# A change to a kernel

A Trainium2 kernel in raw Bass. Each change is traced through the code before it is run; then its result is given, and at the end why.

## The inputs

From the reference program:

~~~python
D_MODEL = 1024
BATCH = 1
SEQ = 256
DEPTH = 2
HEAD_DIM = 64
ROT_DIM = HEAD_DIM // 4
ROPE_THETA = 500000.0
Q_BLOCK = 128
NEG = -1e30
EPS = 1e-6
NSA_HEADS = 8
NSA_GROUPS = 2
NSA_REP = NSA_HEADS // NSA_GROUPS
CMP_LEN = 32
CMP_STRIDE = 16
CMP_HIDDEN = 256
SEL_LEN = 64
SEL_BLOCKS = 16
WINDOW = 512
DSA_HEADS = 8
IDX_HEADS = 8
IDX_DIM = 64
DSA_TOPK = 256
PEER_HEADS = 8
PEER_QDIM = 256
N_KEYS = 128
N_EXPERTS = N_KEYS * N_KEYS
PEER_HALF_TOPK = 16
PEER_TOPK = 16
PEER_TOKEN_BLOCK = 128
PLE_DIM = 256
MIX_A = NSA_HEADS * HEAD_DIM
MIX_B = DSA_HEADS * HEAD_DIM
IN_SIZES = (
    MIX_A,
    6 * NSA_GROUPS * HEAD_DIM,
    3 * NSA_HEADS,
    MIX_B,
    2 * HEAD_DIM,
    IDX_HEADS * IDX_DIM,
    IDX_DIM,
    IDX_HEADS,
    2 * D_MODEL,
)
IN_COLS = sum(IN_SIZES)
kernel_name = 'hybrid_nsa_dsa_peer_ple'
_drawn_inputs = setup_inputs
def setup_inputs(seed: int = 0) -> dict:
    key = jax.random.key(seed)
    ks = jax.random.split(key, 24)
    f32 = jnp.float32
    L = DEPTH
    def nrm(k, shape, scale):
        return jax.random.normal(k, shape, f32) * scale
    def gain(k, shape):
        return 1.0 + 0.05 * jax.random.normal(k, shape, f32)
    offset = jax.random.randint(ks[2], (BATCH, 1), 0, 1024, dtype=jnp.int32)
    positions = offset + jnp.arange(SEQ, dtype=jnp.int32)[None, :]
    return {
        'x': nrm(ks[0], (BATCH, SEQ, D_MODEL), 1.0),
        'p': nrm(ks[1], (DEPTH, BATCH, SEQ, PLE_DIM), 1.0),
        'positions': positions,
        'attn_norm': gain(ks[3], (L, D_MODEL)),
        'w_in': nrm(ks[4], (L, D_MODEL, IN_COLS), D_MODEL ** -0.5),
        'nsa_qk_gain': gain(ks[5], (L, 4, HEAD_DIM)),
        'cmp_pos': nrm(ks[6], (L, 2, CMP_LEN, HEAD_DIM), 0.1),
        'cmp_w1': nrm(ks[7], (L, 2, CMP_LEN * HEAD_DIM, CMP_HIDDEN), (CMP_LEN * HEAD_DIM) ** -0.5),
        'cmp_w2': nrm(ks[8], (L, 2, CMP_HIDDEN, HEAD_DIM), CMP_HIDDEN ** -0.5),
        'dsa_qk_gain': gain(ks[9], (L, 2, HEAD_DIM)),
        'w_branch_a': nrm(ks[10], (L, MIX_A, D_MODEL), MIX_A ** -0.5),
        'w_branch_b': nrm(ks[11], (L, MIX_B, D_MODEL), MIX_B ** -0.5),
        'w_out': nrm(ks[12], (L, D_MODEL, D_MODEL), 0.5 * D_MODEL ** -0.5),
        'ffn_norm': gain(ks[13], (L, D_MODEL)),
        'peer_wq': nrm(ks[14], (L, D_MODEL, PEER_HEADS * PEER_QDIM), D_MODEL ** -0.5),
        'peer_sub_keys': nrm(ks[15], (L, 2, N_KEYS, PEER_QDIM // 2), (PEER_QDIM // 2) ** -0.5),
        'peer_u': nrm(ks[16], (L, N_EXPERTS, D_MODEL), D_MODEL ** -0.5),
        'peer_v': nrm(ks[17], (L, N_EXPERTS, D_MODEL), PEER_HEADS ** -0.5),
        'ple_w': nrm(ks[18], (L, PLE_DIM, D_MODEL), PLE_DIM ** -0.5),
        'ple_gate_w': nrm(ks[19], (L, D_MODEL, D_MODEL), D_MODEL ** -0.5),
        'ple_norm': gain(ks[20], (L, D_MODEL)),
    }
def setup_inputs(seed=0):
    import zlib
    import numpy as np
    out = dict(_drawn_inputs(seed))
    spreads = {}
    factors = {'nsa_qk_gain': 3.166, 'dsa_qk_gain': 2.887}
    for name, (base, spread) in spreads.items():
        noise = np.random.default_rng([zlib.crc32(name.encode()), seed]).standard_normal(out[name].shape)
        drawn = base * np.exp(spread * noise) if base else spread * noise
        out[name] = jnp.asarray(drawn.astype(out[name].dtype))
    for name, factor in factors.items():
        out[name] = (out[name] * factor).astype(out[name].dtype)
    return out
~~~

## The kernel

This version passes the check below. Parts that the changes do not touch are left out, as marked.

~~~python
from contextlib import ExitStack
import concourse.bass as bass
from concourse import mybir
F32 = mybir.dt.float32
BF16 = mybir.dt.bfloat16
I32 = mybir.dt.int32
U32 = mybir.dt.uint32
ALU = mybir.AluOpType
ACT = mybir.ActivationFunctionType
AX = mybir.AxisListType
P = 128
DEPTH, SEQ, D = 2, 256, 1024
NT = SEQ // P
NK = D // P
HD = 64
HEADS = 8
ROT2 = HD // 8
EPS = 1e-6
NEG = -1e30
GONE = -3e38
SCALE = HD ** -0.5
CMP_STRIDE, CMP_LEN, NCMP = 16, 32, 15
CP = 16
TOPK_ROUNDS = 64 // 8
PICKS = 16
NKEYS = 128
PLE = 256
C_NQ, C_KS, C_KW, C_DQ, C_KB, C_IQ, C_IK = 0, 512, 640, 768, 1280, 1344, 1856
C_VS, C_VW, C_CK, C_CV, C_VB, C_NG, C_IW = 1920, 2048, 2176, 2304, 2432, 2496, 2520
ROW = 2528
ROPE_SLOTS, NORM_SLOTS = 30, 21
ROW_BLOCKS = [(b * 512, min(512, ROW - b * 512)) for b in range((ROW + 511) // 512)]
BLK = 1024
B_ROW = 0
B_GATE = B_ROW + 4 * len(ROW_BLOCKS)
B_W1 = B_GATE + 16
B_BR = B_W1 + 8
B_OUT = B_BR + 8
B_WQ = B_OUT + 8
B_EXP = B_WQ + 16
NCHUNK = 128
B_PLEW = B_EXP + 2 * NCHUNK
B_PLEG = B_PLEW + 2
RING = 4
PAIRS = -(-(B_PLEG + 8) // 2)
PAIRS += -PAIRS % RING
BODY = RING
Q_GA, Q_GF, Q_GAIN, Q_CGAIN = 0, 8, 16, 16 + NORM_SLOTS * HD
Q_POS = Q_CGAIN + HD
Q_W2 = Q_POS + 32
Q_SUB = Q_W2 + 4 * HD
Q_PT = Q_SUB + 2 * NKEYS
Q_PLEN = Q_PT + 2 * SEQ
NPARAM = Q_PLEN + D
T_NQ, T_DQ, T_IQ, T_KS, T_KW, T_KB, T_IK = 0, 4, 8, 12, 14, 16, 17
T_SRC = [c + 128 * j for c in (C_NQ, C_DQ, C_IQ) for j in range(4)]
ITEMS = [(b, t, hf) for b in range(3) for t in range(NT) for hf in range(2)]
def build(nc, x_in, stream, params, positions, inv_freq, out):
    ctx = ExitStack()
    with ctx:
        def sb(name, shape, dt=F32):
            return ctx.enter_context(nc.sbuf_tensor(name, shape, dt))
        layer_sems = []
        def sem(name, cleared=True):
            s = ctx.enter_context(nc.semaphore(name))
            if cleared:
                layer_sems.append(s)
            return s
        ps = ctx.enter_context(nc.psum_tensor("ps", [P, 8, 512], F32))
        x = sb("x", [P, NT, D])
        hT = sb("hT", [P, NK, SEQ])
        ring = sb("ring", [P, RING, 2, BLK])
        par = sb("par", [P, NPARAM])
        ident = sb("ident", [P, P])
        iota = sb("iota", [P, P])
        causal = sb("causal", [P, SEQ])
        cmask = sb("cmask", [P, NT, CP])
        cneg = sb("cneg", [P, NT, CP])
        headmask = sb("headmask", [P, HEADS])
        minus_half = sb("minus_half", [P, NT * NORM_SLOTS])
        zero16 = sb("zero16", [P, 512], BF16)
        cos = sb("cos", [P, NT + 1, ROT2])
        sin = sb("sin", [P, NT + 1, ROT2])
        small = sb("small", [P, 512])
        pickT = sb("pickT", [P, 3, SEQ])
        onehot1 = sb("onehot1", [P, 2, 4, P])
        onehot2 = sb("onehot2", [P, 2, 4, P])
        act = onehot1[:, 0, :, :].rearrange("p a b -> p (a b)").rearrange("p (b t) -> p b t", b=2)
        wgt = onehot1[:, 1, :, :].rearrange("p a b -> p (a b)").rearrange("p (b t) -> p b t", b=2)
        big = sb("big", [P, SEQ * NKEYS])
        G = big[:, :].rearrange("p (t i) -> p t i", t=SEQ)
        used = [0]
        def carve(n, *dims, **kw):
            a = big[:, used[0]:used[0] + n]
            used[0] += n
            assert used[0] <= SEQ * NKEYS
            return a.rearrange(*dims, **kw) if dims else a
        xn = carve(NT * D, "p (t d) -> p t d", t=NT)
        rows = carve(NT * ROW, "p (t c) -> p t c", t=NT)
        tmp = carve(NT * NORM_SLOTS * HD)
        qkT = carve(18 * SEQ, "p (s t) -> p s t", s=18)
        gateT = carve(16 * SEQ, "p (m t) -> p m t", m=16)
        Z = carve(2 * 16 * 2 * CP, "p (v j g n) -> p v j g n", v=2, j=16, g=2)
# ... lines 104 to 114 left out
        kdup = carve(NT * 6 * P, "p (t s c) -> p t s c", t=NT, s=6)
        used[0] = over
        sm = carve(2 * 4 * SEQ, "p (i h s) -> p i h s", i=2, h=4)
        prob = carve(2 * 4 * SEQ, "p (i h s) -> p i h s", i=2, h=4)
        probT = carve(2 * 2 * 512, "p (i b c) -> p i b c", i=2, b=2)
        pc = carve(NT * P, "p (t c) -> p t c", t=NT)
        y = carve(2 * NT * 512, "p (m t c) -> p m t c", m=2, t=NT)
        o_tmp = carve(512)
        peak_attention = used[0]
        used[0] = NT * D
        yT = carve(2 * 4 * SEQ, "p (m k t) -> p m k t", m=2, k=4)
        mergedT = carve(NK * SEQ, "p (k t) -> p k t", k=NK)
        gate_prod = carve(2 * SEQ)
        assert used[0] <= NT * D + NT * ROW + NT * NORM_SLOTS * HD
        used[0] = NT * D
        qPT = carve(16 * SEQ, "p (c t) -> p c t", c=16)
        keyscore = carve(NT * 16 * NKEYS, "p (t c n) -> p t c n", t=NT, c=16)
        keyrest = carve(NT * 16 * NKEYS, "p (t c n) -> p t c n", t=NT, c=16)
        top1 = carve(NT * 16 * PICKS, "p (t c k) -> p t c k", t=NT, c=16)
        idx1 = carve(NT * 16 * PICKS, "p (t c k) -> p t c k", t=NT, c=16)
# ... lines 135 to 141 left out
        expo = carve(NT * 128, "p (t h k) -> p t h k", t=NT, h=HEADS)
        used[0] = NT * D
        pw = carve(NT * D, "p (t d) -> p t d", t=NT)
        gate = carve(NT * D, "p (t d) -> p t d", t=NT)
        junk = carve(D)
        idx1u = idx1.bitcast(U32)
        pos2u = pos2.bitcast(U32)
        whichu = which.bitcast(U32)
        ss = small[:, 0:2]
        rstd = small[:, 2:4]
        psq = small[:, 4:6]
        prstd = small[:, 6:8]
        ms = small[:, 8:50].rearrange("p (t s) -> p t s", t=NT)
        msr = small[:, 50:92].rearrange("p (t s) -> p t s", t=NT)
# ... lines 156 to 170 left out
        def bank(b, lo=0, hi=512):
            return ps[:, b, lo:hi]
# ... lines 173 to 177 left out
        pair_full = [sem(f"pair_full{s}", False) for s in range(RING)]
        pair_free = sem("pair_free", False)
# ... lines 180 to 183 left out
        params_in = sem("params_in")
# ... lines 185 to 235 left out
        hot_ready = sem("hot_ready")
        g_ps = sem("g_ps")
        g_ready = sem("g_ready")
        act_ps = sem("act_ps")
        act_ready = sem("act_ready")
        wgt_ready = sem("wgt_ready")
        wgt_used = sem("wgt_used")
        pw_ps = sem("pw_ps")
        pw_ready = sem("pw_ready")
        pg_ps = sem("pg_ps")
        pg_ready = sem("pg_ready")
        ENGINES = 4
        block = ctx.enter_context(nc.Block())
        @block.sync
        def _(sp):
# ... lines 251 to 253 left out
            for s in range(RING):
                sp.dma_start(ring[:, s, :, :], stream[s]).then_inc(pair_full[s], 16)
            with sp.Fori(1, DEPTH * PAIRS // RING) as turn:
                for s in range(RING):
                    need = sp.snap(turn * RING + (s + 1 - RING))
                    src = sp.snap(turn * RING + s)
                    sp.wait_ge(pair_free, need)
                    sp.dma_start(ring[:, s, :, :],
                                 stream[bass.ds(src, 1)].rearrange("o p b c -> p (o b) c")).then_inc(pair_full[s], 16)
            sp.wait_ge(layer_go, DEPTH)
            sp.dma_start(out.rearrange("o (t p) d -> p (o t) d", p=P), x[:, :, :]).then_inc(out_dma, 16)
            sp.wait_ge(out_dma, 16)
        @block.gpsimd
        def _(g):
# ... lines 268 to 289 left out
            with g.Fori(0, DEPTH) as layer:
# ... lines 291 to 294 left out
                g.drain().then_inc(layer_done, 1)
                g.wait_ge(layer_done, layer * ENGINES + ENGINES)
                g.sem_inc(layer_over, 1)
                for s in layer_sems:
# ... lines 299 to 301 left out
        def _(a):
# ... lines 303 to 307 left out
            def norm_squares():
                for t in range(NT):
                    a.activation(junk, x[:, t, :], ACT.Square, accum_out=ss[:, t:t + 1])
                    a.drain()
                a.drain().then_inc(squares, 1)
            def norm_hT(m, b0, gain):
                for j in range(4):
                    a.wait_ge(xT_ps, 4 * m + j + 1)
                    for k in (2 * j, 2 * j + 1):
                        src = bank(b0 + j, (k % 2) * SEQ, (k % 2 + 1) * SEQ)
                        ins = a.activation(hT[:, k, :], src, ACT.Copy,
                                           scale=1.0 if gain is None else par[:, gain + k:gain + k + 1])
                    ins.then_inc(hT_ready, 1)
            with a.Fori(0, DEPTH) as layer:
                a.dma_start(par[:, :], params[bass.ds(layer, 1)].rearrange("o p c -> p (o c)")).then_inc(params_in, 16)
                norm_squares()
                a.wait_ge(params_in, 16)
                norm_hT(0, 4, Q_GA)
                for n, (c0, w) in enumerate([(c0, w) for c0, w in ROW_BLOCKS for t in range(NT)]):
                    a.wait_ge(row_ps, n + 1)
                    a.activation(rows[:, n % NT, c0:c0 + w], bank(n % 4, 0, w), ACT.Copy).then_inc(row_ready, 1)
                a.drain()
                for t in range(NT):
# ... lines 331 to 340 left out
                a.activation(hidT[:, :, :], bank(2, 0, 64).rearrange("p (f c) -> p f c", f=2),
                             ACT.Gelu_apprx_tanh).then_inc(hid_ready, 1)
                a.wait_ge(cmp_ps, 3)
                for half in range(2):
# ... lines 345 to 348 left out
                for n in range(9):
                    a.wait_ge(qk_ps, n + 1)
                    a.activation(qkT[:, 2 * n:2 * n + 2, :], bank(4 + n % 4).rearrange("p (s t) -> p s t", s=2),
                                 ACT.Copy).then_inc(qk_ready, 1)
                for t in range(NT):
                    keys = (t + 1) * P
# ... lines 355 to 366 left out
                a.activation(relu[:, 0:1, :], bank(6, 0, 256).rearrange("p (h s) -> p h s", h=1),
                             ACT.Copy).then_inc(pcT_ready, 1)
                def exps(i):
                    _, t, _ = ITEMS[i]
                    a.wait_ge(sm_ready, i + 1)
                    if i >= 2:
                        a.wait_ge(pT_ps, i - 1)
                    for h in range(4):
                        ins = a.activation(prob[:, i % 2, h, 0:(t + 1) * P], sm[:, i % 2, h, 0:(t + 1) * P], ACT.Exp,
                                           scale=SCALE, bias=nmax[:, i, h:h + 1], accum_out=sums[:, i, h:h + 1])
                    a.drain().then_inc(prob_ready, 1)
                def copies(i):
                    _, t, _ = ITEMS[i]
                    a.wait_ge(pT_ps, i + 1)
                    if i >= 2:
                        a.wait_ge(o_ps, i - 1)
                    for b in range(t + 1):
                        ins = a.activation(probT[:, i % 2, b, :], bank(4 + b), ACT.Copy)
                    ins.then_inc(pT_ready, 1)
# ... lines 386 to 390 left out
                for n in range(4):
                    a.wait_ge(yT_ps, n + 1)
                    a.activation(yT[:, n // 2, 2 * (n % 2):2 * (n % 2) + 2, :],
                                 bank(n).rearrange("p (k t) -> p k t", k=2), ACT.Copy).then_inc(yT_ready, 1)
                a.wait_ge(xn_ready, 2)
                norm_squares()
                norm_hT(1, 4, Q_GF)
                for n in range(8):
                    a.wait_ge(q_ps, n + 1)
                    a.activation(qPT[:, 2 * n:2 * n + 2, :], bank(n % 2).rearrange("p (c t) -> p c t", c=2),
                                 ACT.Copy).then_inc(q_ready, 1)
                    if n % 2:
                        for t in range(NT):
                            a.wait_ge(ks_ps, (n // 2) * 2 + t + 1)
                            a.activation(keyscore[:, t, 2 * n - 2:2 * n + 2, :],
                                         bank(2 + t).rearrange("p (c n) -> p c n", c=4), ACT.Copy).then_inc(ks_ready, 1)
                a.wait_ge(gexp_in, 1)
                a.activation(expo[:, :, :, :], expo[:, :, :, :], ACT.Exp).then_inc(gexp_out, 1)
                a.wait_ge(pickT_ps, 1)
                a.activation(pickT[:, 0:2, :], bank(6).rearrange("p (v t) -> p v t", v=2), ACT.Copy).then_inc(pickT_ready, 1)
                a.activation(pickT[:, 2, :], bank(7, 0, SEQ), ACT.Copy).then_inc(pickT_ready, 1)
                a.sem_inc(g_ready, 2)
                with a.Fori(0, SEQ // 8) as i:
                    for b in range(2):
                        a.wait_ge(g_ps, i * 2 + (b + 3))
                        a.activation(big[:, bass.ds(i * (8 * P) + b * 4 * P, 4 * P)], bank(4 + b),
                                     ACT.Copy).then_inc(g_ready, 1)
                with a.Fori(0, NCHUNK // 2) as i:
                    for b in range(2):
                        a.wait_ge(act_ps, i * 2 + (b + 1))
                        a.wait_ge(wgt_ready, i * 2 + (b + 1))
                        a.activation(act[:, b, :], bank(4 + b, 0, SEQ), ACT.Gelu_apprx_tanh).then_inc(act_ready, 1)
                a.wait_ge(pw_ps, 1)
                for n in range(4):
                    a.activation(pw[:, n // 2, (n % 2) * 512:(n % 2) * 512 + 512], bank(4 + n), ACT.Copy)
                a.drain()
                for t in range(NT):
                    a.activation(junk, pw[:, t, :], ACT.Square, accum_out=psq[:, t:t + 1])
                    a.drain()
                a.drain().then_inc(pw_ready, 1)
# ... lines 431 to 437 left out
                a.drain().then_inc(layer_done, 1)
                a.wait_ge(layer_go, layer + 1)
        @block.vector
        def _(v):
# ... lines 442 to 470 left out
            v.wait_ge(consts_pool, 1)
            def rsqrt_mean(step, src, n):
                v.tensor_scalar(rms_steps[step], src, 1.0 / n, EPS, ALU.mult, ALU.add).then_inc(rms_in, 1)
                v.wait_ge(rms_out, step + 1)
            def norm_x(m):
                v.wait_ge(squares, m + 1)
                rsqrt_mean((0, 3, 5)[m], ss[:, :], D)
                for t in range(NT):
                    ins = v.tensor_scalar(xn[:, t, :], x[:, t, :], rstd[:, t:t + 1], None, ALU.mult)
                ins.then_inc(xn_ready, 1)
            def rope(lo, hi, c, s, shape):
# ... lines 482 to 495 left out
                v.drain()
                v.tensor_tensor(lo, parts[0], parts[1], ALU.subtract)
                return v.tensor_tensor(hi, parts[2], parts[3], ALU.add)
            with v.Fori(0, DEPTH) as layer:
                norm_x(0)
                v.wait_ge(row_ready, 2 * len(ROW_BLOCKS))
                v.wait_ge(params_in, 16)
                nrows = rows[:, :, 0:NORM_SLOTS * HD]
                nslots = nrows.rearrange("p t (s d) -> p t s d", d=HD)
                tslots = tmp.rearrange("p (t s d) -> p t s d", t=NT, d=HD)
# ... lines 506 to 676 left out
                    v.tensor_tensor(xs, bank(n), xs, ALU.add)
                v.drain().then_inc(xn_ready, 1)
                norm_x(1)
                v.wait_ge(ks_ready, 8)
                both = [(t, c) for t in range(NT) for c in range(16)]
                for t, c in both:
                    v.max(top1[:, t, c, 0:8], keyscore[:, t, c, :])
# ... lines 684 to 750 left out
                with v.Fori(0, SEQ // 8) as i:
                    for b in range(2):
                        v.wait_ge(g_ps, i * 2 + (b + 1))
                        for j in range(4):
                            tok = bass.ds(i * 8 + (4 * b + j), 1)
                            v.tensor_scalar(onehot1[:, b, j, :], iota[:, :], pickT[:, 0, tok], None, ALU.is_equal)
                            ins = v.tensor_scalar(onehot2[:, b, j, :], iota[:, :], pickT[:, 1, tok], pickT[:, 2, tok],
                                                  ALU.is_equal, ALU.mult)
                        ins.then_inc(hot_ready, 1)
                v.wait_ge(g_ready, SEQ // 4 + 2)
                v.sem_inc(wgt_ready, 2)
                with v.Fori(0, NCHUNK // 2) as i:
                    for b in range(2):
                        v.wait_ge(act_ready, i * 2 + (b + 1))
                        v.wait_ge(wgt_used, i * 2 + (b + 1))
                        v.tensor_tensor(wgt[:, b, :], act[:, b, :], G[:, :, bass.ds(i * 2 + b, 1)].squeeze(2),
                                        ALU.mult).then_inc(wgt_ready, 1)
                v.wait_ge(wgt_used, NCHUNK + 2)
                for n in range(4):
                    xs = x[:, n // 2, (n % 2) * 512:(n % 2) * 512 + 512]
                    v.tensor_tensor(xs, bank(n), xs, ALU.add)
                v.drain().then_inc(xn_ready, 1)
                v.wait_ge(pw_ready, 1)
                rsqrt_mean(4, psq[:, :], D)
                norm_x(2)
                for t in range(NT):
                    v.scalar_tensor_tensor(pw[:, t, :], pw[:, t, :], prstd[:, t:t + 1], par[:, Q_PLEN:Q_PLEN + D],
                                           ALU.mult, ALU.mult)
                v.drain()
                v.wait_ge(pg_ready, 4)
                for t in range(NT):
                    v.tensor_tensor(pw[:, t, :], pw[:, t, :], gate[:, t, :], ALU.mult)
                v.drain()
                for t in range(NT):
                    v.tensor_tensor(x[:, t, :], x[:, t, :], pw[:, t, :], ALU.add)
                v.drain().then_inc(layer_done, 1)
                v.wait_ge(layer_go, layer + 1)
        @block.tensor
        def _(pe):
            pe.wait_ge(consts_pool, 1)
            pe.wait_ge(consts_dve, 1)
            with pe.Fori(0, DEPTH) as layer:
                turns = PAIRS // RING * 16
                def block_of(n):
                    return ring[:, (n // 2) % RING, n % 2, :]
                def arrive(n):
                    if n % 2 == 0:
                        p = n // 2
                        pe.wait_ge(pair_full[p % RING], layer * turns + 16 * (p // RING + 1))
                owed = [0]
                def settle(ins):
                    if owed[0]:
                        ins.then_inc(pair_free, owed[0])
                        owed[0] = 0
                def norm_T(m, b0):
                    pe.wait_ge(xn_ready, [1, 3, 5][m])
                    for j in range(4):
                        for k in (2 * j, 2 * j + 1):
                            for t in range(NT):
                                ins = pe.transpose(bank(b0 + j, (k % 2) * SEQ + t * P, (k % 2) * SEQ + t * P + P),
                                                   xn[:, t, k * P:(k + 1) * P], ident[:, :])
                                settle(ins)
                        ins.then_inc(xT_ps, 1)
                    pe.wait_ge(hT_ready, 4 * (m + 1))
                norm_T(0, 4)
                for cb, (c0, w) in enumerate(ROW_BLOCKS):
                    for t in range(NT):
# ... lines 818 to 820 left out
                        for k in range(NK):
# ... lines 822 to 828 left out
                            if t == NT - 1 and k == 3:
                                ins.then_inc(pair_free, 1)
                        owed[0] += t == NT - 1
                        ins.then_inc(row_ps, 1)
# ... lines 833 to 854 left out
                def transposes(n):
                    if n >= 4:
                        pe.wait_ge(qk_ready, n - 3)
                    for s in (2 * n, 2 * n + 1):
                        for t in range(NT):
                            src = rows[:, t, T_SRC[s]:T_SRC[s] + P] if s < T_KS else kdup[:, t, s - T_KS, :]
                            ins = pe.transpose(bank(4 + n % 4, (s % 2) * SEQ + t * P, (s % 2) * SEQ + t * P + P),
                                               src, ident[:, :])
                            settle(ins)
                    ins.then_inc(qk_ps, 1)
                pe.wait_ge(mg_ready, 8)
                pe.wait_ge(z_ready, 1)
                for kv in range(2):
                    for b in range(4):
                        blk = B_W1 + 4 * kv + b
                        arrive(blk)
                    for half in range(2):
                        for j in range(16):
                            wv = block_of(B_W1 + 4 * kv + j // 4).rearrange("p (j c) -> p j c", j=4)
                            ins = pe.matmul(bank(2 + kv, half * 32, half * 32 + 32),
                                            wv[:, j % 4, half * P:(half + 1) * P],
                                            Z[:, kv, j, :, :].rearrange("p g n -> p (g n)"),
                                            start=(j == 0), stop=(j == 15))
                            settle(ins)
                            if half == 1 and j == 7:
                                ins.then_inc(pair_free, 1)
                    owed[0] += 1
                    ins.then_inc(cmp_ps, 1)
# ... lines 883 to 895 left out
                def side(h):
                    return (h % 2) * HD
# ... lines 898 to 923 left out
                for t in range(NT):
                    pe.matmul(bank(t), relu[:, 0, t * P:(t + 1) * P], vcblk[:, :, :].rearrange("p h d -> p (h d)"),
                              start=True, stop=True).then_inc(oc_ps, 1)
                pe.wait_ge(y_added, 1)
                def scores(i):
# ... lines 929 to 941 left out
                def prob_T(i):
                    _, t, _ = ITEMS[i]
                    pe.wait_ge(prob_ready, i + 1)
                    if i >= 1:
                        pe.wait_ge(pT_ready, i)
                    for b in range(t + 1):
                        for j in range(4):
                            ins = pe.transpose(bank(4 + b, j * P, (j + 1) * P), prob[:, i % 2, j, b * P:(b + 1) * P],
                                               ident[:, :])
                    ins.then_inc(pT_ps, 1)
                def outputs(i):
                    b, t, hf = ITEMS[i]
                    pe.wait_ge(pT_ready, i + 1)
                    if i >= 2:
                        pe.wait_ge(y_added, i)
                    for j in range(4):
                        col = (C_VS + (4 * hf + j) // 4 * HD, C_VW + (4 * hf + j) // 4 * HD, C_VB)[b]
                        for kb in range(t + 1):
                            ins = pe.matmul(bank(6 + i % 2, j * HD, (j + 1) * HD),
                                            probT[:, i % 2, kb, j * P:(j + 1) * P], rows[:, kb, col:col + HD],
                                            start=(kb == 0), stop=(kb == t))
                    ins.then_inc(o_ps, 1)
# ... lines 964 to 981 left out
                for m in range(NK):
# ... lines 983 to 995 left out
                    owed[0] += m % 2
                def streamed(blk, b0, left, nk):
                    for k in range(nk):
                        arrive(blk + k)
                        for n in range(4):
                            t = n // 2
                            ins = pe.matmul(bank(b0 + n), left[:, k, t * P:(t + 1) * P],
                                            block_of(blk + k)[:, (n % 2) * 512:(n % 2) * 512 + 512],
                                            start=(k == 0), stop=(k == nk - 1))
                            settle(ins)
                        if k % 2 and k < nk - 1:
                            ins.then_inc(pair_free, 1)
                    owed[0] += 1
                    return ins
                pe.wait_ge(br_ready, NK)
                streamed(B_OUT, 0, mergedT, NK).then_inc(wo_ps, 1)
                norm_T(1, 4)
                sub = par[:, Q_SUB:Q_SUB + 2 * NKEYS].rearrange("p (s n) -> p s n", s=2)
# ... lines 1014 to 1045 left out
                with pe.Fori(0, SEQ // 8) as i:
                    for b in range(2):
                        pe.wait_ge(hot_ready, i * 2 + (b + 1))
                        pe.wait_ge(g_ready, i * 2 + (b + 1))
                        for j in range(4):
                            ins = pe.matmul(bank(4 + b, j * P, (j + 1) * P), onehot2[:, b, j, :], onehot1[:, b, j, :],
                                            start=True, stop=True)
                        ins.then_inc(g_ps, 1)
                for n in range(4):
                    pe.matmul(bank(n), zero16[:, 0:P], zero16[:, :], start=True, stop=False, skip_group_check=True)
                pe.wait_ge(g_ready, SEQ // 4 + 2)
                pe.sem_inc(wgt_used, 2)
                arrive(B_EXP)
                for c in range(2):
                    wv = block_of(B_EXP + c).rearrange("p (k c) -> p k c", k=NK)
                    for k in range(NK):
                        ins = pe.matmul(bank(4 + c, 0, SEQ), wv[:, k, :], hT[:, k, :],
                                        start=(k == 0), stop=(k == NK - 1))
                    ins.then_inc(act_ps, 1)
                def chunk(j, i, first_pair, with_act):
                    slot = (first_pair + j) % RING
                    step = (first_pair + j) // RING
                    c = i * BODY + j
                    pe.wait_ge(pair_full[slot], layer * turns + (i * 16 + 16 * (step + 1)))
                    pe.wait_ge(wgt_ready, c + 3)
                    for n in range(4):
                        t = n // 2
                        ins = pe.matmul(bank(n), wgt[:, j % 2, t * P:(t + 1) * P],
                                        ring[:, slot, 0, (n % 2) * 512:(n % 2) * 512 + 512],
                                        start=False, stop=False, skip_group_check=True)
                        if n == 0:
                            ins.then_inc(pair_free, 1)
                    ins.then_inc(wgt_used, 1)
                    if with_act:
                        wv = ring[:, slot, 1, :].rearrange("p (k c) -> p k c", k=NK)
                        for k in range(NK):
                            ins = pe.matmul(bank(4 + j % 2, 0, SEQ), wv[:, k, :], hT[:, k, :],
                                            start=(k == 0), stop=(k == NK - 1))
                        ins.then_inc(act_ps, 1)
                first_pair = B_EXP // 2 + 1
                with pe.Fori(0, NCHUNK // BODY - 1) as i:
                    for j in range(BODY):
                        chunk(j, i, first_pair, True)
                last = NCHUNK // BODY - 1
                for j in range(BODY - 2):
                    chunk(j, last, first_pair, True)
                p = B_EXP // 2 + NCHUNK - 1
                pe.wait_ge(pair_full[p % RING], layer * turns + 16 * (p // RING + 1))
                for b in range(2):
                    pe.wait_ge(wgt_ready, NCHUNK - 2 + b + 3)
                    for n in range(4):
                        t = n // 2
                        ins = pe.matmul(bank(n), wgt[:, b, t * P:(t + 1) * P],
                                        ring[:, p % RING, b, (n % 2) * 512:(n % 2) * 512 + 512],
                                        start=False, stop=(b == 1), skip_group_check=True)
                        if b == 0 and n == 0:
                            ins.then_inc(pair_free, 1)
                    ins.then_inc(wgt_used, 1)
                owed[0] += 1
                streamed(B_PLEW, 4, par[:, Q_PT:Q_PT + 2 * SEQ].rearrange("p (k t) -> p k t", k=2), 2).then_inc(pw_ps, 1)
                norm_T(2, 0)
                pe.wait_ge(pw_ready, 1)
                streamed(B_PLEG, 4, hT, NK).then_inc(pg_ps, 1)
                for p in range((B_PLEG + 8) // 2, PAIRS):
                    pe.wait_ge(pair_full[p % RING], layer * turns + 16 * (p // RING + 1))
                    owed[0] += 1
                pe.drain().then_inc(pair_free, owed[0])
                pe.drain().then_inc(layer_done, 1)
                pe.wait_ge(layer_go, layer + 1)
def _stream(i):
    import numpy as np
# ... lines 1117 to 1127 left out
        def columns(w):
            return w.reshape(NK, P, -1, P).transpose(2, 1, 0, 3).reshape(-1, P, BLK)
# ... lines 1130 to 1147 left out
    par = np.zeros((DEPTH, P, NPARAM), np.float32)
# ... lines 1149 to 1162 left out
def kernel(**inputs):
# ... lines 1164 to 1177 left out
        "in_positions": posl,
        "in_inv_freq": np.ascontiguousarray(np.broadcast_to(inv, (P, ROT2))),
    }
    nc = bacc.Bacc("TRN2", target_bir_lowering=False, num_devices=1)
    args = [nc.dram_tensor(n, a.shape, mybir.dt.from_np(a.dtype), kind="ExternalInput").ap() for n, a in arrays.items()]
    o = nc.dram_tensor("out_0", (1, SEQ, D), F32, kind="ExternalOutput").ap()
    build(nc, *args, o)
    r = run(nc, [arrays], core_ids=[0])
    return r.results[0]["out_0"]
~~~

## The check

Each version is built for the chip and then run in the instruction-level simulator with its race detector on. The run must end, and the outputs must be finite and agree with the reference within bounds. A version can fail by a data race, a semaphore race, a deadlock, NaN or inf, wrong values, a read of memory that it has not written, or a refusal by the build. The simulator fills memory that was never written with NaN and refuses most reads of bytes that still belong to an earlier tile. The race detector takes semaphore waits and drains, with what follows from them, as order. Queue order serves between TensorE's matmuls and transposes, except in the row-tile case below; on another engine it does not order a compute instruction's write after an earlier compute instruction's read, whatever the distance. It also counts as data races, when nothing orders them, two engines on one PSUM bank and 32-partition quadrant, reads included; two matmuls from different row tiles of one tiling mode into one bank and quadrant; and two Pool instructions in which different Q7 cores both read or both write the same 16 partitions, the cores being counted from each operand's start partition. A wait on an engine's compute instruction covers its earlier compute instructions. Most reads of SBUF or PSUM bytes last written under another tensor's name are refused, padding included.

## Change 1, to the kernel above

~~~diff
--- before.py
+++ after.py
@@ -2,6 +2,7 @@
 import concourse.bass as bass
 from concourse import mybir
 F32 = mybir.dt.float32
+F32R = mybir.dt.float32r
 BF16 = mybir.dt.bfloat16
 I32 = mybir.dt.int32
 U32 = mybir.dt.uint32
@@ -41,15 +42,16 @@
 NCHUNK = 128
 B_PLEW = B_EXP + 2 * NCHUNK
 B_PLEG = B_PLEW + 2
-RING = 4
+RING = 2
 PAIRS = -(-(B_PLEG + 8) // 2)
 PAIRS += -PAIRS % RING
-BODY = RING
+BODY = 2
 Q_GA, Q_GF, Q_GAIN, Q_CGAIN = 0, 8, 16, 16 + NORM_SLOTS * HD
 Q_POS = Q_CGAIN + HD
 Q_W2 = Q_POS + 32
 Q_SUB = Q_W2 + 4 * HD
-Q_PT = Q_SUB + 2 * NKEYS
+Q_END = Q_SUB + 2 * NKEYS
+Q_PT = Q_END
 Q_PLEN = Q_PT + 2 * SEQ
 NPARAM = Q_PLEN + D
 T_NQ, T_DQ, T_IQ, T_KS, T_KW, T_KB, T_IK = 0, 4, 8, 12, 14, 16, 17
@@ -69,8 +71,11 @@
         ps = ctx.enter_context(nc.psum_tensor("ps", [P, 8, 512], F32))
         x = sb("x", [P, NT, D])
         hT = sb("hT", [P, NK, SEQ])
+        hs = sb("hs", [P, 2, NK * SEQ], F32R)
+        split = sb("split", [P, 2, 2, 2, BLK], F32R)
+        wgt = sb("wgt", [P, 2, 2, SEQ], F32R)
         ring = sb("ring", [P, RING, 2, BLK])
-        par = sb("par", [P, NPARAM])
+        pT = sb("pT", [P, 2 * SEQ])
         ident = sb("ident", [P, P])
         iota = sb("iota", [P, P])
         causal = sb("causal", [P, SEQ])
@@ -83,10 +88,10 @@
         sin = sb("sin", [P, NT + 1, ROT2])
         small = sb("small", [P, 512])
         pickT = sb("pickT", [P, 3, SEQ])
-        onehot1 = sb("onehot1", [P, 2, 4, P])
-        onehot2 = sb("onehot2", [P, 2, 4, P])
-        act = onehot1[:, 0, :, :].rearrange("p a b -> p (a b)").rearrange("p (b t) -> p b t", b=2)
-        wgt = onehot1[:, 1, :, :].rearrange("p a b -> p (a b)").rearrange("p (b t) -> p b t", b=2)
+        rest = hT[:, :, :].rearrange("p k t -> p (k t)")
+        onehot1 = rest[:, 0:1024].rearrange("p (b j i) -> p b j i", b=2, j=4)
+        onehot2 = rest[:, 1024:2048].rearrange("p (b j i) -> p b j i", b=2, j=4)
+        act = rest[:, 0:2 * SEQ].rearrange("p (b t) -> p b t", b=2)
         big = sb("big", [P, SEQ * NKEYS])
         G = big[:, :].rearrange("p (t i) -> p t i", t=SEQ)
         used = [0]
@@ -96,6 +101,7 @@
             assert used[0] <= SEQ * NKEYS
             return a.rearrange(*dims, **kw) if dims else a
         xn = carve(NT * D, "p (t d) -> p t d", t=NT)
+        par = carve(Q_END)
         rows = carve(NT * ROW, "p (t c) -> p t c", t=NT)
         tmp = carve(NT * NORM_SLOTS * HD)
         qkT = carve(18 * SEQ, "p (s t) -> p s t", s=18)
@@ -118,15 +124,14 @@
         prob = carve(2 * 4 * SEQ, "p (i h s) -> p i h s", i=2, h=4)
         probT = carve(2 * 2 * 512, "p (i b c) -> p i b c", i=2, b=2)
         pc = carve(NT * P, "p (t c) -> p t c", t=NT)
-        y = carve(2 * NT * 512, "p (m t c) -> p m t c", m=2, t=NT)
+        y = big[:, 0:NT * D].rearrange("p (m t c) -> p m t c", m=2, t=NT)
         o_tmp = carve(512)
-        peak_attention = used[0]
-        used[0] = NT * D
+        used[0] = NT * D + Q_END
         yT = carve(2 * 4 * SEQ, "p (m k t) -> p m k t", m=2, k=4)
         mergedT = carve(NK * SEQ, "p (k t) -> p k t", k=NK)
         gate_prod = carve(2 * SEQ)
-        assert used[0] <= NT * D + NT * ROW + NT * NORM_SLOTS * HD
-        used[0] = NT * D
+        assert used[0] <= NT * D + Q_END + NT * ROW + NT * NORM_SLOTS * HD
+        used[0] = NT * D + Q_END
         qPT = carve(16 * SEQ, "p (c t) -> p c t", c=16)
         keyscore = carve(NT * 16 * NKEYS, "p (t c n) -> p t c n", t=NT, c=16)
         keyrest = carve(NT * 16 * NKEYS, "p (t c n) -> p t c n", t=NT, c=16)
@@ -143,7 +148,8 @@
         used[0] = NT * D
         pw = carve(NT * D, "p (t d) -> p t d", t=NT)
         gate = carve(NT * D, "p (t d) -> p t d", t=NT)
-        junk = carve(D)
+        plen = carve(D)
+        junk = big[:, SEQ * NKEYS - D:SEQ * NKEYS]
         idx1u = idx1.bitcast(U32)
         pos2u = pos2.bitcast(U32)
         whichu = which.bitcast(U32)
@@ -236,6 +242,10 @@
         hot_ready = sem("hot_ready")
         g_ps = sem("g_ps")
         g_ready = sem("g_ready")
+        hs_ready = sem("hs_ready")
+        hi_ready = sem("hi_ready")
+        lo_ready = sem("lo_ready")
+        plen_in = sem("plen_in")
         act_ps = sem("act_ps")
         act_ready = sem("act_ready")
         wgt_ready = sem("wgt_ready")
@@ -319,9 +329,11 @@
                                            scale=1.0 if gain is None else par[:, gain + k:gain + k + 1])
                     ins.then_inc(hT_ready, 1)
             with a.Fori(0, DEPTH) as layer:
-                a.dma_start(par[:, :], params[bass.ds(layer, 1)].rearrange("o p c -> p (o c)")).then_inc(params_in, 16)
+                mine = params[bass.ds(layer, 1)].rearrange("o p c -> p (o c)")
+                a.dma_start(par, mine[:, 0:Q_END]).then_inc(params_in, 16)
+                a.dma_start(pT[:, :], mine[:, Q_PT:Q_PLEN]).then_inc(params_in, 16)
                 norm_squares()
-                a.wait_ge(params_in, 16)
+                a.wait_ge(params_in, 32)
                 norm_hT(0, 4, Q_GA)
                 for n, (c0, w) in enumerate([(c0, w) for c0, w in ROW_BLOCKS for t in range(NT)]):
                     a.wait_ge(row_ps, n + 1)
@@ -395,6 +407,8 @@
                 a.wait_ge(xn_ready, 2)
                 norm_squares()
                 norm_hT(1, 4, Q_GF)
+                a.drain()
+                a.activation(hs[:, 0, :], hT[:, :, :].rearrange("p k t -> p (k t)"), ACT.Copy).then_inc(hs_ready, 1)
                 for n in range(8):
                     a.wait_ge(q_ps, n + 1)
                     a.activation(qPT[:, 2 * n:2 * n + 2, :], bank(n % 2).rearrange("p (c t) -> p c t", c=2),
@@ -415,12 +429,33 @@
                         a.wait_ge(g_ps, i * 2 + (b + 3))
                         a.activation(big[:, bass.ds(i * (8 * P) + b * 4 * P, 4 * P)], bank(4 + b),
                                      ACT.Copy).then_inc(g_ready, 1)
-                with a.Fori(0, NCHUNK // 2) as i:
-                    for b in range(2):
-                        a.wait_ge(act_ps, i * 2 + (b + 1))
-                        a.wait_ge(wgt_ready, i * 2 + (b + 1))
-                        a.activation(act[:, b, :], bank(4 + b, 0, SEQ), ACT.Gelu_apprx_tanh).then_inc(act_ready, 1)
+                first_pair = B_EXP // 2
+                turns = PAIRS // RING * 16
+                def round_block(slot, blk):
+                    a.activation(split[:, slot, blk, 0, :], ring[:, slot, blk, :], ACT.Copy).then_inc(hi_ready, 1)
+                def gelu(j, acts, weights):
+                    a.wait_ge(act_ps, acts)
+                    a.wait_ge(wgt_ready, weights)
+                    a.activation(act[:, j % 2, :], bank(4 + j % 2, 0, SEQ), ACT.Gelu_apprx_tanh).then_inc(act_ready, 1)
+                a.wait_ge(pair_full[first_pair % RING], layer * turns + 16 * (first_pair // RING + 1))
+                for c in range(2):
+                    round_block(first_pair % RING, c)
+                with a.Fori(0, NCHUNK // BODY - 1) as i:
+                    for j in range(BODY):
+                        slot, step = (first_pair + 1 + j) % RING, (first_pair + 1 + j) // RING
+                        a.wait_ge(pair_full[slot], layer * turns + (i * 16 + 16 * (step + 1)))
+                        a.wait_ge(wgt_used, i * BODY + (j + 2))
+                        round_block(slot, 0)
+                        gelu(j, i * BODY + (j + 1), i * BODY + (j + 1))
+                        round_block(slot, 1)
+                last_pair = first_pair + NCHUNK - 1
+                a.wait_ge(pair_full[last_pair % RING], layer * turns + 16 * (last_pair // RING + 1))
+                a.wait_ge(wgt_used, NCHUNK)
+                for j in range(BODY):
+                    round_block(last_pair % RING, j)
+                    gelu(j, NCHUNK - 1 + j, NCHUNK - 1 + j)
                 a.wait_ge(pw_ps, 1)
+                a.dma_start(plen, mine[:, Q_PLEN:NPARAM]).then_inc(plen_in, 16)
                 for n in range(4):
                     a.activation(pw[:, n // 2, (n % 2) * 512:(n % 2) * 512 + 512], bank(4 + n), ACT.Copy)
                 a.drain()
@@ -499,7 +534,7 @@
             with v.Fori(0, DEPTH) as layer:
                 norm_x(0)
                 v.wait_ge(row_ready, 2 * len(ROW_BLOCKS))
-                v.wait_ge(params_in, 16)
+                v.wait_ge(params_in, 32)
                 nrows = rows[:, :, 0:NORM_SLOTS * HD]
                 nslots = nrows.rearrange("p t (s d) -> p t s d", d=HD)
                 tslots = tmp.rearrange("p (t s d) -> p t s d", t=NT, d=HD)
@@ -677,6 +712,9 @@
                     v.tensor_tensor(xs, bank(n), xs, ALU.add)
                 v.drain().then_inc(xn_ready, 1)
                 norm_x(1)
+                v.wait_ge(hs_ready, 1)
+                v.tensor_tensor(hs[:, 1, :], hT[:, :, :].rearrange("p k t -> p (k t)"), hs[:, 0, :].bitcast(F32),
+                                ALU.subtract).then_inc(hs_ready, 1)
                 v.wait_ge(ks_ready, 8)
                 both = [(t, c) for t in range(NT) for c in range(16)]
                 for t, c in both:
@@ -759,13 +797,36 @@
                         ins.then_inc(hot_ready, 1)
                 v.wait_ge(g_ready, SEQ // 4 + 2)
                 v.sem_inc(wgt_ready, 2)
-                with v.Fori(0, NCHUNK // 2) as i:
-                    for b in range(2):
-                        v.wait_ge(act_ready, i * 2 + (b + 1))
-                        v.wait_ge(wgt_used, i * 2 + (b + 1))
-                        v.tensor_tensor(wgt[:, b, :], act[:, b, :], G[:, :, bass.ds(i * 2 + b, 1)].squeeze(2),
-                                        ALU.mult).then_inc(wgt_ready, 1)
-                v.wait_ge(wgt_used, NCHUNK + 2)
+                first_pair = B_EXP // 2
+                def rest_of(slot, block):
+                    return v.tensor_tensor(split[:, slot, block, 1, :], ring[:, slot, block, :],
+                                           split[:, slot, block, 0, :].bitcast(F32), ALU.subtract)
+                def weights(j, chunk, acts, used):
+                    v.wait_ge(act_ready, acts)
+                    v.tensor_tensor(act[:, j % 2, :], act[:, j % 2, :], G[:, :, chunk].squeeze(2), ALU.mult)
+                    v.drain()
+                    v.wait_ge(wgt_used, used)
+                    v.tensor_copy(wgt[:, j % 2, 0, :], act[:, j % 2, :])
+                    v.drain()
+                    v.tensor_tensor(wgt[:, j % 2, 1, :], act[:, j % 2, :], wgt[:, j % 2, 0, :].bitcast(F32),
+                                    ALU.subtract).then_inc(wgt_ready, 1)
+                v.wait_ge(hi_ready, 2)
+                rest_of(first_pair % RING, 0)
+                rest_of(first_pair % RING, 1).then_inc(pair_free, 1)
+                with v.Fori(0, NCHUNK // BODY - 1) as i:
+                    for j in range(BODY):
+                        slot = (first_pair + 1 + j) % RING
+                        v.wait_ge(hi_ready, i * (2 * BODY) + (2 * j + 3))
+                        rest_of(slot, 0).then_inc(lo_ready, 1)
+                        weights(j, bass.ds(i * BODY + j, 1), i * BODY + (j + 1), i * BODY + (j + 2))
+                        v.wait_ge(hi_ready, i * (2 * BODY) + (2 * j + 4))
+                        rest_of(slot, 1).then_inc(pair_free, 1)
+                for j in range(BODY):
+                    c = NCHUNK - BODY + j
+                    v.wait_ge(hi_ready, NCHUNK * 2 - 1 + j)
+                    rest_of((first_pair + NCHUNK - 1) % RING, j).then_inc((lo_ready, pair_free)[j], 1)
+                    weights(j, bass.ds(c, 1), c + 1, c + 2)
+                v.wait_ge(wgt_used, NCHUNK + 3)
                 for n in range(4):
                     xs = x[:, n // 2, (n % 2) * 512:(n % 2) * 512 + 512]
                     v.tensor_tensor(xs, bank(n), xs, ALU.add)
@@ -773,8 +834,9 @@
                 v.wait_ge(pw_ready, 1)
                 rsqrt_mean(4, psq[:, :], D)
                 norm_x(2)
-                for t in range(NT):
-                    v.scalar_tensor_tensor(pw[:, t, :], pw[:, t, :], prstd[:, t:t + 1], par[:, Q_PLEN:Q_PLEN + D],
+                v.wait_ge(plen_in, 16)
+                for t in range(NT):
+                    v.scalar_tensor_tensor(pw[:, t, :], pw[:, t, :], prstd[:, t:t + 1], plen,
                                            ALU.mult, ALU.mult)
                 v.drain()
                 v.wait_ge(pg_ready, 4)
@@ -865,11 +927,10 @@
                 pe.wait_ge(mg_ready, 8)
                 pe.wait_ge(z_ready, 1)
                 for kv in range(2):
-                    for b in range(4):
-                        blk = B_W1 + 4 * kv + b
-                        arrive(blk)
                     for half in range(2):
                         for j in range(16):
+                            if half == 0 and j % 4 == 0:
+                                arrive(B_W1 + 4 * kv + j // 4)
                             wv = block_of(B_W1 + 4 * kv + j // 4).rearrange("p (j c) -> p j c", j=4)
                             ins = pe.matmul(bank(2 + kv, half * 32, half * 32 + 32),
                                             wv[:, j % 4, half * P:(half + 1) * P],
@@ -1054,55 +1115,45 @@
                 for n in range(4):
                     pe.matmul(bank(n), zero16[:, 0:P], zero16[:, :], start=True, stop=False, skip_group_check=True)
                 pe.wait_ge(g_ready, SEQ // 4 + 2)
-                pe.sem_inc(wgt_used, 2)
-                arrive(B_EXP)
-                for c in range(2):
-                    wv = block_of(B_EXP + c).rearrange("p (k c) -> p k c", k=NK)
+                pe.sem_inc(wgt_used, 3)
+                first_pair = B_EXP // 2
+                pe.wait_ge(hs_ready, 2)
+                PASSES = ((0, 0), (0, 1), (1, 0))
+                def pre_act(b, slot, block):
                     for k in range(NK):
-                        ins = pe.matmul(bank(4 + c, 0, SEQ), wv[:, k, :], hT[:, k, :],
-                                        start=(k == 0), stop=(k == NK - 1))
-                    ins.then_inc(act_ps, 1)
-                def chunk(j, i, first_pair, with_act):
-                    slot = (first_pair + j) % RING
-                    step = (first_pair + j) // RING
-                    c = i * BODY + j
-                    pe.wait_ge(pair_full[slot], layer * turns + (i * 16 + 16 * (step + 1)))
-                    pe.wait_ge(wgt_ready, c + 3)
+                        for n, (s_, m) in enumerate(PASSES):
+                            ins = pe.matmul(bank(4 + b, 0, SEQ), split[:, slot, block, s_, k * P:(k + 1) * P],
+                                            hs[:, m, k * SEQ:(k + 1) * SEQ], start=(k == 0 and n == 0),
+                                            stop=(k == NK - 1 and n == 2))
+                    return ins
+                def product(b, slot, block, last=False):
                     for n in range(4):
                         t = n // 2
-                        ins = pe.matmul(bank(n), wgt[:, j % 2, t * P:(t + 1) * P],
-                                        ring[:, slot, 0, (n % 2) * 512:(n % 2) * 512 + 512],
-                                        start=False, stop=False, skip_group_check=True)
-                        if n == 0:
-                            ins.then_inc(pair_free, 1)
-                    ins.then_inc(wgt_used, 1)
-                    if with_act:
-                        wv = ring[:, slot, 1, :].rearrange("p (k c) -> p k c", k=NK)
-                        for k in range(NK):
-                            ins = pe.matmul(bank(4 + j % 2, 0, SEQ), wv[:, k, :], hT[:, k, :],
-                                            start=(k == 0), stop=(k == NK - 1))
-                        ins.then_inc(act_ps, 1)
-                first_pair = B_EXP // 2 + 1
+                        for s_, m in PASSES:
+                            ins = pe.matmul(bank(n), wgt[:, b, s_, t * P:(t + 1) * P],
+                                            split[:, slot, block, m, (n % 2) * 512:(n % 2) * 512 + 512],
+                                            start=False, stop=last and s_ == 1, skip_group_check=True)
+                    return ins
+                pe.wait_ge(pair_free, layer * PAIRS + (first_pair + 1))
+                for c in range(2):
+                    pre_act(c, first_pair % RING, c).then_inc(act_ps, 1)
+                def chunk(i, j):
+                    slot = (first_pair + 1 + j) % RING
+                    pe.wait_ge(lo_ready, i * BODY + (j + 1))
+                    pe.wait_ge(wgt_ready, i * BODY + (j + 3))
+                    product(j % 2, slot, 0).then_inc(wgt_used, 1)
+                    pe.wait_ge(pair_free, layer * PAIRS + (i * BODY + (first_pair + j + 2)))
+                    return slot
                 with pe.Fori(0, NCHUNK // BODY - 1) as i:
                     for j in range(BODY):
-                        chunk(j, i, first_pair, True)
-                last = NCHUNK // BODY - 1
-                for j in range(BODY - 2):
-                    chunk(j, last, first_pair, True)
-                p = B_EXP // 2 + NCHUNK - 1
-                pe.wait_ge(pair_full[p % RING], layer * turns + 16 * (p // RING + 1))
-                for b in range(2):
-                    pe.wait_ge(wgt_ready, NCHUNK - 2 + b + 3)
-                    for n in range(4):
-                        t = n // 2
-                        ins = pe.matmul(bank(n), wgt[:, b, t * P:(t + 1) * P],
-                                        ring[:, p % RING, b, (n % 2) * 512:(n % 2) * 512 + 512],
-                                        start=False, stop=(b == 1), skip_group_check=True)
-                        if b == 0 and n == 0:
-                            ins.then_inc(pair_free, 1)
-                    ins.then_inc(wgt_used, 1)
-                owed[0] += 1
-                streamed(B_PLEW, 4, par[:, Q_PT:Q_PT + 2 * SEQ].rearrange("p (k t) -> p k t", k=2), 2).then_inc(pw_ps, 1)
+                        pre_act(j % 2, chunk(i, j), 1).then_inc(act_ps, 1)
+                pe.wait_ge(lo_ready, NCHUNK - 1)
+                pe.wait_ge(wgt_ready, NCHUNK + 1)
+                product(0, (first_pair + NCHUNK - 1) % RING, 0).then_inc(wgt_used, 1)
+                pe.wait_ge(pair_free, layer * PAIRS + (first_pair + NCHUNK))
+                pe.wait_ge(wgt_ready, NCHUNK + 2)
+                product(1, (first_pair + NCHUNK - 1) % RING, 1, True).then_inc(wgt_used, 1)
+                streamed(B_PLEW, 4, pT[:, :].rearrange("p (k t) -> p k t", k=2), 2).then_inc(pw_ps, 1)
                 norm_T(2, 0)
                 pe.wait_ge(pw_ready, 1)
                 streamed(B_PLEG, 4, hT, NK).then_inc(pg_ps, 1)
@@ -1178,7 +1229,7 @@
         "in_positions": posl,
         "in_inv_freq": np.ascontiguousarray(np.broadcast_to(inv, (P, ROT2))),
     }
-    nc = bacc.Bacc("TRN2", target_bir_lowering=False, num_devices=1)
+    nc = bacc.Bacc("TRN2", target_bir_lowering=False, num_devices=1, dynamic_dma_scratch_size=256)
     args = [nc.dram_tensor(n, a.shape, mybir.dt.from_np(a.dtype), kind="ExternalInput").ap() for n, a in arrays.items()]
     o = nc.dram_tensor("out_0", (1, SEQ, D), F32, kind="ExternalOutput").ap()
     build(nc, *args, o)
~~~

### Trace

1. Hunks in order.
- `F32R` is a new dtype name. `RING` 4→2, `BODY` fixed at 2. `Q_END` is named.
- New tensors are `hs`, `split`, `wgt` (all F32R) and `pT`. `par` becomes a carve of `big`.
- `onehot1`, `onehot2` and `act` become views of `hT`. `y` moves to `big[:, 0:2048]`, `plen` is a new carve, and `junk` goes to the end of `big`.
- New semaphores are `hs_ready`, `hi_ready`, `lo_ready`, `plen_in`.
- ScalarE: two parameter DMAs (`params_in` 32), the `hs` high half, rounding of ring blocks into `split`, and a late DMA of `plen`.
- VectorE: low halves (`rest_of`), split weights, `pair_free` increments.
- TensorE: W1 arrivals are interleaved, and three F32R passes go to banks 0-3 and 4-5. `dynamic_dma_scratch_size=256`.

2. Constants. ROW has 5 blocks, so B_GATE=20, B_W1=36, B_BR=44, B_OUT=52, B_WQ=60, B_EXP=76, B_PLEW=332, B_PLEG=334. 342 blocks make 171 pairs, padded to 172 for a ring of 2 as for 4. `turns` = 86·16 = 1376. `first_pair` = 38, slot 0. `Q_PT` keeps 1968, so the host layout is unmoved.

3. Space, in bytes per partition.
- x 8192, hT 8192, hs 16384, split 32768, wgt 4096, ring 16384, pT 2048: 88064.
- ident 512, iota 512, causal 1024, cmask and cneg 256, headmask 32, minus_half 168, zero16 1024, cos and sin 192, small 2048, pickT 3072: 8840.
- big 131072. The total is 227976.

The Trainium skill's SBUF page gives 224 KiB active, 229376 bytes, less the descriptor scratch, normally 16 KiB. With 256 bytes of scratch, about 1,000 remain. Alignment padding of the few odd sizes is tens of bytes. It fits if the argument means bytes per partition, and the old total of 211272 against about 212,800 supports that reading. Whether Pool issues a DMA needing more scratch is in omitted lines.

4. Can a ring of two deadlock before the experts? Pair n loads after `pair_free` ≥ n−1.
- A row block needs two pairs. The first is freed at `t == NT - 1 and k == 3`; the second is owed and settled on a later instruction. The arrivals are in omitted lines; interleaved with k, they advance.
- W1, kv=0: j=0 takes pair 18, j=8 takes pair 19. Pair 18 is freed at half 1, j=7. In kv=1, j=0 takes pair 20, its matmul settles pair 19, and j=8 takes pair 21. With all arrivals in front, that settle would have come too late; the hunk moved them.
- `streamed` frees after each odd k, so it alternates slots without stalling.

5. Pair count in the expert phase. TensorE first waits for `layer * PAIRS + 39`, which is pairs 0..38. VectorE adds pair 38 after `hi_ready` 2. Pair 37 must have been settled in the omitted WQ lines; transposes and key-score matmuls follow it there. If so, could VectorE's 38 stand in for TensorE's 37 at the wait for pair 39? VectorE first passes `g_ready` 66, which follows the one-hot matmuls and therefore the settle. Last: `rest_of(..., 1)` takes the count to 38+128=166, TensorE waits for 166, and only then does `streamed(B_PLEW...)` add more. The two engines' increments never interleave.

6. `split` reuse, chunk c in pair 39+c. Block 0 rounds after `wgt_used` ≥ c+2. The seed is 3 and product k gives k+4, so product c−2 has finished. For c=1 the wait of 3 is met by the seed alone: is slot 0, block 0 (pair 38) still being read? ScalarE's `gelu` at c=0 already waited for `act_ps` 1, which ends that `pre_act`. Block 1 rounds after `gelu(c)` waited `act_ps` ≥ c+1, the value of chunk c−2's `pre_act`. Middle, c=60: `wgt_used` 62, `act_ps` 61. Last pair 165, slot 1: predecessor c=124, `wgt_used` 128, `act_ps` 127. VectorE's low halves follow `hi_ready` 2c+3 and 2c+4 and inherit these waits; the tail uses 255 and 256 of 2+252+2.

7. Ring refill: `pair_free` rises on block 1's subtraction, after both `hi_ready` waits, so both readers are covered. TensorE no longer reads the ring here. ScalarE's data wait at i, j=0 is slot 1, step 19, `i*16+320`: pair 39+2i is turn 19+i, needing 16·(20+i). Equal.

8. `wgt` and `act`. `weights` waits `act_ready` c+1, multiplies in place, drains, waits `wgt_used` c+2 (product c−2), copies, drains, subtracts. `wgt_ready` becomes c+3, exactly TensorE's wait. `gelu` c overwrites `act` after `wgt_ready` c+1, which is weights c−2. Tail: `lo_ready` 127 = 126+1, `wgt_ready` 129 and 130, and VectorE's `wgt_used` 131 = 3+128.

9. Is there a cycle? At chunk c VectorE needs ScalarE's block 0 then gelu c; ScalarE needs act c (`pre_act` c−2), weights c−2 and product c−2; TensorE's chunk c needs weights c and block 1, which ScalarE rounds after gelu c. Each edge goes to an earlier step, so it runs.

10. PSUM. `pre_act` of chunk c rewrites bank 4+c%2 after `wgt_ready` c+3, hence after gelu c read it. `streamed(B_PLEW, 4, ...)` follows `wgt_ready` 130, so both last gelus are done. Banks 0-3 open with the `zero16` matmul with `start=True`, and every product has `start=False`. The skill's PSUM page has such writes add where bits are set, which the full-bank opener guarantees.

11. Overlays.
- One-hots over `hT`: the WQ matmuls precede `ks_ready` 8, and ScalarE's read of `hT` precedes `hs_ready` 1. VectorE's own read precedes its one-hot writes by the top-k work; the drains there are omitted. The intervening cross-engine `gexp_in`, `pickT` and `ks_ready` exchanges suggest them but do not print one.
- `act` over `onehot1`: gelu waits `act_ps`, after all one-hot matmuls.
- `norm_T(2)` waits `xn_ready` 5, after the last weights, before `hT` is rewritten.
- `par` lies below `rows`. `G` is written after its last use in key scores, and the next layer loads it after `layer_go`.
- `plen` and `junk` overlay `G`: both follow `pw_ps`, hence weights 127. `plen_in` 16 precedes VectorE's read.
- `y` over `xn`: the transposes of `norm_T(0)` are long done; `norm_x(1)` writes after `wo_ps`.

12. `params_in` totals 32 and both waiters ask for 32, so partial sums of two DMAs cannot pass.

13. Arithmetic. Stationary and moving are both F32R, each written by a ScalarE or VectorE instruction into an F32R tensor. High·high, high·low and low·high are summed, so the dropped term is second order in the rounding. `hs` matches `(k t)`, `split` matches `(k c)`, and columns `n%2` match the banks.

14. Weighing. No printed wait is short and no count disagrees. The riskiest new access is ScalarE's rounding into slot 0 at c=1, where the seed of 3 orders nothing; `a.wait_ge(act_ps, acts)` in the preceding gelu closes it. Residual risk lies in the roughly 1,000 spare bytes with the shrunken scratch, and in the omitted settle of pair 37. The forecast is a pass.

Verdict before the run: it passes the check (chance of passing: 77 in 100).

### Result

The version passed the check.

## Why change 1 passed

A near version deadlocked:

~~~text
DeadlockException: Deadlock detected!
simulate(): machine quiescent with 57 timeline(s) still parked — deadlock:
  core 0 I-119: parked on SemWait { wait: SyncWait { sync_type: semaphore, id: 114, ant_name: Some("rms_in"), wait_mode: sem_ge_imm, wait_value: Some(3), wait_reg: None }, receive_overhead_ns: 35 }
  core 0 I-2050: parked on SemWait { wait: SyncWait { sync_type: semaphore, id: 106, ant_name: Some("pair_full1"), wait_mode: sem_ge_reg, wait_value: None, wait_reg: Some("PE_tmp_2046") }, receive_overhead_ns: 29 }
[cut]
~~~

From that version to this one:

~~~diff
--- before.py
+++ after.py
@@ -928,9 +928,8 @@
                 pe.wait_ge(z_ready, 1)
                 for kv in range(2):
-                    for b in range(4):
-                        blk = B_W1 + 4 * kv + b
-                        arrive(blk)
                     for half in range(2):
                         for j in range(16):
+                            if half == 0 and j % 4 == 0:
+                                arrive(B_W1 + 4 * kv + j // 4)
                             wv = block_of(B_W1 + 4 * kv + j // 4).rearrange("p (j c) -> p j c", j=4)
                             ins = pe.matmul(bank(2 + kv, half * 32, half * 32 + 32),
~~~

The easiest break is the ring of two. Pair n loads only after `pair_free` reaches n−1; with four slots it needed n−3. A pair released through `owed` is counted only when a later TensorE instruction passes `settle(ins)`, or at the layer's closing `pe.drain()`.

In the W1 section kv=0 uses pairs 18 and 19, kv=1 uses 20 and 21. Pair 19 is left by `owed[0] += 1`. Pair 21 needs `pair_free` 20, so pair 19 must be settled first. The line `if half == 0 and j % 4 == 0:` lets the j=0 matmul of kv=1 run on pair 20 and settle pair 19 before j=8 waits for pair 21.

The near version ran `arrive(blk)` for all four blocks first. Its wait for pair 21 (slot 1) stood before the matmul that would settle pair 19, so the sync queue never issued the load. The message shows an instruction parked on `pair_full1` with a TensorE register, and `rms_in` 3 starved, likely downstream. It does not name the pair: pair 19 could have stopped it earlier if pair 17 was still owed, which unprinted lines decide. With four slots pair 21 needed only 18.

The rule, from the code: no wait for a pair may precede, on the same engine, the instruction that frees its slot.

On a chip. No chip run of this version is shown, and a pass in the simulator leaves that open.

The trace in hindsight. The forecast was right; step 4 decided it, and it foresaw the near version's deadlock.

Step 4 also says "`streamed` frees after each odd k". False: `if k % 2 and k < nk - 1` leaves the last pair to `owed`, so with nk=8 only k=1, 3, 5 free at once.

Step 11 says of `plen` and `junk` "both follow `pw_ps`". False for `junk`: `norm_squares()` also writes it at the layer's start and before `norm_hT(1, 4, Q_GF)`, when `G` is not live.

The semaphore counts hold on recount, and so does the total of 227976 bytes. Step 3's reading of the scratch argument was a guess; step 5's settle of pair 37 and step 11's drains rested on left-out lines. For build and simulator, the pass settles that the tensors fit and that both orders hold; it does not settle the argument's unit.

To carry over. When a ring is made shallower, recompute for each wait how many pairs must be free, and check that any deferred release among those, on the same engine, is attached to an instruction issued before that wait.
